# A change to a kernel

A Trainium2 kernel in Tile. Each change is traced through the code before it is run; then its result is given, and at the end why.

## The inputs

From the reference program:

~~~python
D_MODEL = 1024
BATCH = 1
SEQ = 256
DEPTH = 2
MLA_HEADS = 6
MLA_Q_RANK = 384
MLA_KV_RANK = 256
MLA_NOPE = 64
MLA_ROPE = 32
MLA_QK = MLA_NOPE + MLA_ROPE
MLA_V = 64
DIFF_HEADS = 4
DIFF_QK = 64
DIFF_V = 2 * DIFF_QK
GQA_HEADS = 6
GQA_KV_HEADS = 2
GQA_GROUP = GQA_HEADS // GQA_KV_HEADS
GQA_DIM = 64
GRID_W = 64
Q_BLOCK = 128
ROPE_THETA = 10000.0
EPS = 1e-6
FFN_HIDDEN = -(-(8 * D_MODEL) // (3 * 256)) * 256
IN_SIZES = [
    MLA_Q_RANK, MLA_KV_RANK, MLA_ROPE,
    DIFF_HEADS * 2 * DIFF_QK, DIFF_HEADS * 2 * DIFF_QK, DIFF_HEADS * DIFF_V,
    GQA_HEADS * GQA_DIM, GQA_KV_HEADS * GQA_DIM, GQA_KV_HEADS * GQA_DIM,
]
IN_WIDTH = sum(IN_SIZES)
IN_OFFSETS = [int(v) for v in np.cumsum(IN_SIZES)[:-1]]
MIX_WIDTH = MLA_HEADS * MLA_V + DIFF_HEADS * DIFF_V + GQA_HEADS * GQA_DIM
HEAD_DIM = 64
NA_HEADS = 8
NA_WIDTH = NA_HEADS * HEAD_DIM
NA_KH_MAX = 8
NA_KW = 16
NA_QCOLS = 16
NA_KCOLS = NA_QCOLS + NA_KW
SW_HEADS = 8
SW_KV_HEADS = 2
SW_WINDOW = 128
def setup_inputs(seed=0):
    out = dict(first_inputs(seed))
    for name, value in second_inputs(seed + 1).items():
        if name != "x":
            out[name + "_2"] = value
    return out
def setup_inputs(seed=0):
    import zlib
    import numpy as np
    out = dict(_drawn_inputs(seed))
    spreads = {}
    factors = {'mla_q_norm': 8.0,
     'mla_kv_norm': 8.0,
     'mla_q_gain': 8.0,
     'mla_k_gain': 8.0,
     'diff_q_gain': 4.109,
     'diff_k_gain': 3.832,
     'diff_out_gain': 4.325,
     'gqa_q_gain': 8.0,
     'gqa_k_gain': 8.0,
     'ffn_norm': 3.022,
     'emb_ln_g_2': 7.748,
     'emb_ln_b_2': 7.743,
     'b_gate_2': 34.288,
     'na_rpb_2': 8.0,
     'sw_sink_2': 64.0}
    for name, (base, spread) in spreads.items():
        noise = np.random.default_rng([zlib.crc32(name.encode()), seed]).standard_normal(out[name].shape)
        drawn = base * np.exp(spread * noise) if base else spread * noise
        out[name] = __import__('jax').numpy.asarray(drawn.astype(out[name].dtype))
    for name, factor in factors.items():
        out[name] = (out[name] * factor).astype(out[name].dtype)
    return out
~~~

## The kernel

This version passes the check below. Parts that the changes do not touch are left out, as marked.

~~~python
import math
from contextlib import ExitStack
import numpy as np
import concourse.bacc as bacc
import concourse.bass as bass
import concourse.tile as tile
from concourse import mybir
from concourse.bass_utils import run_bass_kernel_spmd
F32 = mybir.dt.float32
F32R = mybir.dt.float32r
I32 = mybir.dt.int32
AF = mybir.ActivationFunctionType
OP = mybir.AluOpType
AX = mybir.AxisListType.X
PSUM = bass.MemoryType.PSUM
D = 1024
L = 2
FF = 2816
FFE = 3584
NE = 8
EPS = 1e-6
LN_EPS = 1e-5
ALPHA = (2 * L) ** 0.25
NEG = -1e30
SLOTS = 128
# ... lines 26 to 47 left out
TABS = _o
CST_W = dict(ident=128, ltri=128, ones=128, iota=128, tie=64)
CST_O = {}
# ... lines 51 to 56 left out
UAHEAD = 9
W1 = (1.0, 0.75, 0.8, 1.0)
W2 = (1.12, 1.12)
class Feed:
    def __init__(self, nc, wsp, rings):
        self.nc, self.wsp, self.rings = nc, wsp, rings
        self.units, self.pieces = [], []
        self.raws, self.tiles = {}, {}
        self.nu = self.np = 0
    def plan(self, W, nk, c0, n, cap=1024, ring="r1", off=0):
# ... lines 67 to 70 left out
        for u in range(0, nk, kk):
            kn = min(kk, nk - u)
            self.units.append((W[u * 128:(u + kn) * 128, c0:c0 + n], kn, n, ring))
            for s in range(0, kn, sk):
                m = min(sk, kn - s)
                self.pieces.append((len(self.units) - 1, s, m, n))
                out.append((len(self.pieces) - 1, off + u + s, m))
        return out
    def load(self, upto):
        while self.nu < min(upto, len(self.units)):
            ap, kn, n, ring = self.units[self.nu]
            if ring not in self.rings:
                return
            raw = self.rings[ring].tile([128, kn, n], F32, name="raw", tag="raw")
            self.nc.sync.dma_start(raw, ap.rearrange("(k p) n -> p k n", p=128))
            self.raws[self.nu] = raw
            self.nu += 1
    def split(self, upto):
        while self.np < min(upto, len(self.pieces)):
            u, s, m, n = self.pieces[self.np]
            self.load(u + UAHEAD)
            if u not in self.raws:
                return
            raw = self.raws[u]
            hi = self.wsp.tile([128, m, n], F32R, name="whi", tag="whi")
            lo = self.wsp.tile([128, m, n], F32R, name="wlo", tag="wlo")
            self.nc.scalar.activation(hi, raw[:, s:s + m], AF.Copy)
            self.nc.vector.tensor_sub(lo, raw[:, s:s + m], hi.bitcast(F32))
# ... lines 99 to 103 left out
def drain(g):
    for _ in g:
        pass
class Fill:
    def __init__(self, gen):
        self.gen, self.spent, self.due, self.done, self.held = gen, 0.0, 0.0, set(), False
    def step(self):
# ... lines 111 to 115 left out
        if isinstance(c, str):
            self.done.add(c)
# ... lines 118 to 124 left out
        self.held = False
        self.due = max(self.due, self.spent)
    def drive(self, main, each):
        for _ in main:
# ... lines 129 to 131 left out
def build(tc, T, out, stop=None):
    with ExitStack() as ctx:
        _build(ctx, tc, T, out, stop)
def _build(ctx, tc, T, out, stop):
    nc = tc.nc
    V, S, P, G = nc.vector, nc.scalar, nc.tensor, nc.gpsimd
    cst = ctx.enter_context(tc.tile_pool(name="cst", bufs=1))
    ring = ctx.enter_context(tc.tile_pool(name="ring", bufs=5))
    wsp = ctx.enter_context(tc.tile_pool(name="wsp", bufs=5))
    sm = ctx.enter_context(tc.tile_pool(name="sm", bufs=4))
    rings = {"r1": ring}
    feed = Feed(nc, wsp, rings)
    X = cst.tile([128, 2, D], F32, name="X")
    xs = T["x"].rearrange("(t p) d -> p t d", p=128)
    nc.sync.dma_start(X[:, 0], xs[:, 0])
    cc = cst.tile([128, CSTS], F32, name="cc")
    S.dma_start(cc, T["cst"])
    nc.sync.dma_start(X[:, 1], xs[:, 1])
    C = {k: cc[:, CST_O[k]:CST_O[k] + w] for k, w in CST_W.items()}
    ident = C["ident"]
    cols = cst.tile([128, L, COLS], F32, name="cols")
    G.dma_start(cols, T["cols"])
    def col(l, k, i=0):
        o = COL_O[k] + i
        return cols[:, l, o:o + 1]
    def brow(dst, name, off, n):
        src = T[name]
        G.dma_start(dst, bass.AP(tensor=src.tensor, offset=src.offset + off, ap=[[0, 128], [1, n]]))
    rows = {}
    def row(l, k):
        return rows[l][:, ROW_O[k]:ROW_O[k] + ROW_W[k]]
    mhalf = cst.tile([128, 32], F32, name="mhalf")
    V.memset(mhalf, -0.5)
    def rsq(src, mul, add, name):
        shp = list(src.shape)
        n = int(np.prod(shp[1:]))
        t = sm.tile(shp, F32, name=name + "v", tag="rsqv")
        V.tensor_scalar(t, src, mul, add, op0=OP.mult, op1=OP.add)
        r = sm.tile(shp, F32, name=name, tag="rsqr")
        mh = mhalf[:, :n]
        if len(shp) == 3:
            mh = mh.rearrange("p (a b) -> p a b", a=shp[1])
        G.tensor_tensor(r, t, mh, op=OP.pow)
        return r
    def bc(ap, n):
        return ap[:, :, None].to_broadcast(list(ap.shape) + [n])
    def bc4(r, n):
        return r[:, :, :, None].to_broadcast(list(r.shape) + [n])
    def split_t(ps, hi, lo, g=None):
        if g is not None:
            S.activation(hi, ps, AF.Copy, scale=g)
            V.scalar_tensor_tensor(lo, ps, g, hi.bitcast(F32), op0=OP.mult, op1=OP.subtract)
        else:
# ... lines 185 to 196 stand in the diff
            return (act.tile([128, m, 256], F32R, name="th", tag="th", bufs=3),
                    act.tile([128, m, 256], F32R, name="tl", tag="tl", bufs=3))
        def xb_t(src, m, th, tl, t, g=None):
            ps = pp.tile([128, m, 128], F32, name="tps", tag="pp")
            for k in range(m):
                P.transpose(ps[:, k], src[:, k * 128:k * 128 + 128], ident)
            ts = slice(t * 128, t * 128 + 128)
            split_t(ps, th[:, :, ts], tl[:, :, ts], g)
        def xb(src, m, g=None):
            th, tl = tpair(m)
            for t in range(2):
                xb_t(src[:, t], m, th, tl, t, g)
            return th, tl
        def xgain(src, m, gain):
            th, tl = tpair(m)
            for k in range(m):
                ps = pp.tile([128, 256], F32, name="tps", tag="pp")
                for t in range(2):
                    P.transpose(ps[:, t * 128:t * 128 + 128], src[:, t, k * 128:k * 128 + 128], ident)
                split_t(ps, th[:, k], tl[:, k], gain(k))
            return th, tl
        def mm3(ps, xt, k, t, hi, lo, first, last):
            xh, xl = xt
            ts = slice(t * 128, t * 128 + 128)
            P.matmul(ps, xh[:, k, ts], hi, start=first, stop=False)
            P.matmul(ps, xh[:, k, ts], lo, start=False, stop=False)
            P.matmul(ps, xl[:, k, ts], hi, start=False, stop=last)
        def lin(xt, plan, n, evac, mid=None, at=8):
            nk = plan[-1][1] + plan[-1][2]
            cost = 6 * n / 2400
            ps = [pp.tile([128, n], F32, name="mmp", tag="pp") for _ in range(2)]
            if mid is None:
                for i, k0, m in plan:
                    hi, lo = feed.get(i)
                    for j in range(m):
                        k = k0 + j
                        for t in range(2):
                            mm3(ps[t], xt[k // 4], k % 4, t, hi[:, j], lo[:, j], k == 0, k == nk - 1)
# ... lines 235 to 238 left out
            for t in range(2):
                for i, k0, m in plan:
                    hi, lo = feed.get(i, plan[0][0] + 5)
                    for j in range(m):
# ... lines 243 to 245 left out
                        mm3(ps[t], xt()[k // 4], k % 4, t, hi[:, j], lo[:, j], k == 0, k == nk - 1)
# ... lines 247 to 250 left out
        def lin_t(xbs, plans, evac, mid=None, at=4, after=None, before=None):
            ps = [[pp.tile([128, 512], F32, name="mmp", tag="pp") for _ in range(2)] for _ in range(2)]
            nb = len(plans)
            def mm(i, xt, t, k, hi, lo, m):
                for j in range(2):
                    js = slice(j * 512, j * 512 + 512)
                    mm3(ps[j][t], xt, k, t, hi[:, 0, js], lo[:, 0, js], i == 0 and k == 0, i == nb - 1 and k == m - 1)
            nxt = xbs[0]()
            for i, plan in enumerate(plans):
                cur = nxt
                m = len(plan)
                if i < nb - 1 and not (i == 0 and mid):
                    for q, (p, k, _) in enumerate(plan):
                        hi, lo = feed.get(p)
# ... lines 265 to 270 left out
                for t in range(2):
                    for q, (p, k, _) in enumerate(plan):
                        hi, lo = feed.get(p, plan[0][0] + 5)
# ... lines 274 to 289 left out
        def headsq(src, nh, d, name):
            o = sm.tile([128, 2, nh], F32, name=name, tag="hssq")
            m = nh if nh * d <= 512 else nh // 2
            for h in range(0, nh, m):
                j = hd.tile([128, 2, m, d], F32, name="hsq", tag="big")
                S.activation(j, src[:, :, h:h + m], AF.Square)
                V.tensor_reduce(o[:, :, h:h + m], j, axis=AX, op=OP.add)
            return o
        class Norm:
            def __init__(self, i, gname=None, goff=0):
                self.i = i
                self.g = tok([128, D], "ng")
                self.r, self.xg, self.st = [None, None], [None, None], [None, None]
                if i is None:
                    brow(self.g, gname, goff, D)
                else:
                    self.b = tok([128, D], "nb_")
                    brow(self.g, "lnrows", i * 2 * D, D)
                    brow(self.b, "lnrows", (i * 2 + 1) * D, D)
            def part(self, t, j):
                js = slice(j * 512, j * 512 + 512)
                if self.i is None:
                    if j == 0:
                        self.xg[t] = tok([128, D], "xg")
                        self.st[t] = sm.tile([128, 2], F32, name="xss", tag="xss")
                    V.tensor_mul(self.xg[t][:, js], X[:, t, js], self.g[:, js])
                    junk = hd.tile([128, 512], F32, name="junk", tag="big")
                    S.activation(junk, X[:, t, js], AF.Square, accum_out=self.st[t][:, j:j + 1])
                else:
                    if j == 0:
                        self.st[t] = sm.tile([128, 2, 6], F32, name="st", bufs=2)
                    V.bn_stats(self.st[t][:, j], X[:, t, js])
            def norm(self, t):
                if self.i is None:
                    o = sm.tile([128, 1], F32, name="xs1", tag="xs1")
                    V.tensor_add(o, self.st[t][:, 0:1], self.st[t][:, 1:2])
                    self.r[t] = rsq(o, 1.0 / D, EPS, "rx")
                    return
                mv = sm.tile([128, 2], F32, name="mv", bufs=2)
                V.bn_aggr(mv, self.st[t])
                r = rsq(mv[:, 1:2], 1.0, LN_EPS, "lnr")
                for j in range(2):
                    js = slice(j * 512, j * 512 + 512)
                    V.scalar_tensor_tensor(X[:, t, js], X[:, t, js], mv[:, 0:1], self.g[:, js],
                                           op0=OP.subtract, op1=OP.mult)
                for j in range(2):
                    js = slice(j * 512, j * 512 + 512)
                    V.scalar_tensor_tensor(X[:, t, js], X[:, t, js], r, self.b[:, js], op0=OP.mult, op1=OP.add)
            def xpose(self, t):
                if t == 0:
                    self.xt = [tpair(4), tpair(4)]
                src = X[:, t] if self.i is not None else self.xg[t]
                for b in range(2):
                    xb_t(src[:, b * 512:b * 512 + 512], 4, *self.xt[b], t)
            def resid(self, j, t, ps):
                js = slice(j * 512, j * 512 + 512)
                V.tensor_add(X[:, t, js], ps, X[:, t, js])
                self.part(t, j)
            def resid2(self, j, t, ps):
                js = slice(j * 512, j * 512 + 512)
                V.scalar_tensor_tensor(X[:, t, js], X[:, t, js], ALPHA, ps, op0=OP.mult, op1=OP.add)
                self.part(t, j)
        def qkT(q, k=None, kcol=None):
            ps = pp.tile([128, 2, 256], F32, name="qtp", tag="pp")
            srcs = [q] if k is None else [q, k]
            n, w = len(srcs), q(0).shape[-1]
# ... lines 356 to 366 left out
        def scores(q, qi, k, ki, rows_):
            sp = pp.tile([128, 2, 256], F32, name="sps", tag="pp")
            for t in range(2):
                ts = slice(t * 128, t * 128 + 128)
# ... lines 371 to 374 left out
        def softmax_e(sp, sc):
            mx = sm.tile([128, 2], F32, name="mx")
# ... lines 377 to 380 left out
            den = sm.tile([128, 2], F32, name="den")
# ... lines 382 to 387 left out
        def softmax_b(sp, bias, sink=None):
            e = hd.tile([128, 2, 258], F32, name="E2", tag="E", bufs=4)
            mx = sm.tile([128, 2], F32, name="mx")
# ... lines 391 to 398 left out
            den = sm.tile([128, 2], F32, name="den")
# ... lines 400 to 456 left out
        def rope(dst, src, tbl, nh, ng, f, pair=False):
# ... lines 458 to 515 left out
        PM = plan_moe(feed, T)
        def ffn(N, plan, M, evac, rstd):
            h = [tok([128, 2, n], "h") for _, n in FC]
            up, down = plan
            def hb(k0, m):
                th, tl = tpair(m)
                for t in range(2):
# ... lines 523 to 526 left out
                    ts = slice(t * 128, t * 128 + 128)
# ... lines 528 to 530 left out
            for ci, (c0, n) in enumerate(FC):
# ... lines 532 to 539 left out
                if ci == 0:
                    drain(lin(lambda: N.xt, up[ci][0], n, evg, lambda: N.xpose(1), 4 if rstd else 8))
                else:
                    drain(lin(N.xt, up[ci][0], n, evg))
                if ci == len(FC) - 1:
                    x0 = xbs[0]()
                drain(lin(N.xt, up[ci][1], n, evu))
            drain(lin_t([lambda: x0] + xbs[1:], down, evac, after=M.norm, before=lambda: M.xpose(0)))
# ... lines 548 to 550 left out
        def layer1(l, N):
# ... lines 552 to 562 left out
            def small():
                lv = row(l, "lam").rearrange("p (a b d) -> p a b d", a=2, b=2)
                lp = sm.tile([128, 2, 64], F32, name="lp", bufs=1)
                V.tensor_mul(lp, lv[:, :, 0], lv[:, :, 1])
                ls = sm.tile([128, 2], F32, name="ls", bufs=1)
                V.tensor_reduce(ls, lp, axis=AX, op=OP.add)
                le = sm.tile([128, 2], F32, name="le", bufs=1)
                S.activation(le, ls, AF.Exp)
                V.tensor_sub(nlam, le[:, 1:2], le[:, 0:1])
                V.tensor_scalar(nlam, nlam, 1.0, -linit, op0=OP.mult, op1=OP.add)
                V.tensor_mul(mcol, col(l, "gq"), col(l, "gk"))
                V.tensor_scalar(dcol, col(l, "dout"), 1.0 - linit, None, op0=OP.mult)
# ... lines 575 to 581 left out
            drain(lin(lambda: N.xt, p["gq"], 384, ev(gq), lambda: N.xpose(1), 4 if l else 8))
            drain(lin(N.xt, p["gkv"], 256, ev(gkv)))
# ... lines 584 to 594 left out
            drain(lin(N.xt, p["cq"], 384, ev(cq)))
# ... lines 596 to 620 left out
            st = {}
# ... lines 622 to 691 left out
            def msm(h):
                return lambda o: softmax_e(scores(o, 0, o, 1, slice(0, 96)), st["sq"][h // 3][:, :, h % 3])
# ... lines 694 to 697 left out
            oss = sm.tile([128, 2, 4], F32, name="oss", bufs=1)
            def dqk(h):
                hs = slice(h * 128, h * 128 + 128)
                return lambda: qkT(lambda t: st["dq"][:, t, hs], lambda t: st["dk"][:, t, hs])
            def dsm(h):
                def f(o):
                    es = [softmax_e(scores(o, 0, o, 1, slice(m * 64, m * 64 + 64)),
                                    st["sdq"][:, :, h * 2 + m]) for m in range(2)]
                    (e0, r0), (e1, r1) = es
                    c1_ = sm.tile([128, 2], F32, name="c1_")
                    V.tensor_scalar(c1_, r1, nlam, None, op0=OP.mult)
                    for t in range(2):
                        V.tensor_scalar(e0[:, t], e0[:, t], r0[:, t:t + 1], None, op0=OP.mult)
                        V.scalar_tensor_tensor(e0[:, t], e1[:, t], c1_[:, t:t + 1], e0[:, t], op0=OP.mult, op1=OP.add)
                    return e0, None
                return f
            def dfin(h):
                mh = mixb[:, :, h * 128:h * 128 + 128]
                def f(o, _):
                    j = hd.tile([128, 2, 128], F32, name="oj", tag="PT")
                    for t in range(2):
                        S.activation(j[:, t], o[:, t], AF.Square, accum_out=oss[:, t, h:h + 1])
                    S.activation(mh, o, AF.Copy)
                    ro = rsq(oss[:, :, h], 1.0 / 128, EPS, "ro")
                    V.tensor_mul(mh, mh, bc(ro, 128))
                return f
            heads = [Head(dqk(h), dsm(h), lambda k, h=h: st["dv"][:, k, h * 128:h * 128 + 128], 128, dfin(h))
# ... lines 725 to 729 left out
            M = st["M"] = Norm(None, "ffn", l * D)
            drain(st["wo"])
            return M
        def mixer(l, N):
            p = P2[l]
            def evs(dst, sc=1.0):
                def f(t, ps):
                    S.activation(dst[:, t], ps, AF.Copy, scale=sc)
                return f
            sq = tok([128, 2, 4, 2, 64], "sqp")
            def evq(t, ps):
                S.activation(sq[:, t].rearrange("p i v d -> p v i d"), ps.rearrange("p (v i d) -> p v i d", v=2, i=4),
                             AF.Copy, scale=0.125)
            skv = tk2([128, 2, 256], "skv")
            nq, nk = tok([128, 2, 512], "nq"), tok([128, 2, 512], "nk")
            drain(lin(lambda: N.xt, p["sq"], 512, evq, lambda: N.xpose(1)))
            drain(lin(N.xt, p["skv"], 256, evs(skv)))
            swm = tk2([128, 2, 256], "swm")
            G.dma_start(swm, T["swm"])
            skr = act.tile([128, 2, 2, 64], F32, name="skr", tag="gkr")
            V.tensor_copy(skr, skv[:, :, :128].rearrange("p t (h d) -> p t h d", h=2))
            for src, nh in ((sq.rearrange("p t i v d -> p t (i v) d"), 8), (skr, 2)):
                a = src[:, :, :, :16]
                t1 = hd.tile([128, 2, nh, 16], F32, name="pr1", tag="big")
                t2 = hd.tile([128, 2, nh, 16], F32, name="pr2", tag="big")
                V.tensor_mul(t1, a, TB["sc"][:, :, None].to_broadcast([128, 2, nh, 16]))
                for hf in range(2):
                    V.tensor_mul(t2[:, :, :, hf * 8:hf * 8 + 8], src[:, :, :, 8 - hf * 8:16 - hf * 8],
                                 TB["ss"][:, :, None, hf * 8:hf * 8 + 8].to_broadcast([128, 2, nh, 8]))
                V.tensor_add(a, t1, t2)
            mixn, mixs = tok([128, 2, 512], "mixn"), tok([128, 2, 512], "mixs")
            gts = []
            def gates(c):
                bg = tk2([128, 512], "bg")
                brow(bg, "b_gate_2", l * 2048 + c * 512, 512)
                gt = tok([128, 2, 512], "gt")
                gts.append(gt)
                yield from lin(N.xt, p["g"][c], 512, lambda t, ps: V.tensor_add(gt[:, t], ps, bg))
            bx = {}
            def fill1():
                yield from lin(N.xt, p["nq"], 512, evs(nq, 0.125))
                yield from lin(N.xt, p["nk"], 512, evs(nk))
                yield "na"
                yield from lin(N.xt, p["nv"], 512, evs(nv))
# ... lines 774 to 781 left out
            for _ in range(3):
# ... lines 783 to 785 left out
            def fin(dst):
                return lambda o, rs: V.tensor_mul(dst, o, bc(rs, dst.shape[-1]))
            def sqk(i, v):
                def f():
                    if kT[0] is None:
                        kT[0] = qkT(lambda t: skr[:, t].rearrange("p h d -> p (h d)"))
                    if v == 0:
                        kT.append(qkT(lambda t: sq[:, t, i].rearrange("p v d -> p (v d)")))
                    return kT[-1]
                return f
            def ssm(h, v):
                return lambda o: softmax_b(scores(o, 0, kT[0], 0, slice(v * 64, v * 64 + 64)), swm,
                                           sink[:, l, h:h + 1])
# ... lines 799 to 801 left out
            nv = tok([128, 2, 512], "nv")
            fill.drive(pipe.run(heads), W2[0])
            qk = {}
            def nqk(pr, v):
                def f():
                    if v == 0:
                        ps_ = slice(pr * 128, pr * 128 + 128)
                        qk[pr] = qkT(lambda t: nq[:, t, ps_], lambda t: nk[:, t, ps_])
                    bias = hd.tile([128, 2, 256], F32, name="nab", tag="nab")
                    G.dma_start(bias, T["nab"][l, pr * 2 + v].rearrange("(t p) k -> p t k", p=128))
                    return qk[pr], bias
                return f
            def nsm(v):
                return lambda o: softmax_b(scores(o[0], 0, o[0], 1, slice(v * 64, v * 64 + 64)), o[1])
# ... lines 816 to 818 left out
            fill.until("na")
            fill.drive(pipe.run(heads[:4]), W2[1])
            fill.until("|nv")
            fill.drive(pipe.run(heads[4:]), W2[1])
            fill.drive(pipe.flush(), W2[1])
            while fill.step():
                pass
            for c in range(2, 4):
                S.activation(gts[c], gts[c], AF.Sigmoid)
            def ev_s(j, t, ps):
                V.tensor_mul(gts[2 + j][:, t], gts[2 + j][:, t], ps)
            def ev_n(j, t, ps):
                V.tensor_mul(gts[j][:, t], gts[j][:, t], ps)
                V.tensor_add(gts[j][:, t], gts[j][:, t], gts[2 + j][:, t])
            g = lin_t([lambda: bx["s"]], p["bs"], ev_s)
            for i, _ in enumerate(g):
                if i == 1:
                    bx["n"] = xb(mixn, 4)
                    if l == L - 1:
                        c2.close()
                        open_ring2()
                    for c in range(2):
                        S.activation(gts[c], gts[c], AF.Sigmoid)
            ut = [tpair(4) for _ in range(2)]
            def ux(b, t):
                xb_t(gts[b][:, t], 4, *ut[b], t)
            drain(lin_t([lambda: bx["n"]], p["bn"], ev_n, before=lambda: ux(0, 0)))
            def second():
                ux(1, 0)
                ux(1, 1)
                return ut[1]
            M = Norm(1 + 2 * l)
            drain(lin_t([lambda: ut[0], second], p["out"], M.resid2, mid=lambda: ux(0, 1), at=2, after=M.norm,
                        before=lambda: M.xpose(0)))
            return M
# ... lines 854 to 860 stand in the diff
        TB = {k: tab[:, :, TAB_O[k]:TAB_O[k] + w] for k, w in TAB_W.items()}
        sink = cst.tile([128, L, 8], F32, name="sink")
        brow(sink, "sink", 0, L * 8)
        for t in range(2):
            for j in range(2):
                N.part(t, j)
            N.norm(t)
        N.xpose(0)
        for l in range(L):
            M = layer1(l, N)
            N = Norm(None, "attn", D) if l == 0 else Norm(0)
            ffn(M, P1[l]["ffn"], N, N.resid, True)
            if stop == f"a{l}":
                return emit()
        if stop == "emb":
            N.xpose(1)
            return emit()
        for l in range(L):
            M = mixer(l, N)
            if stop == f"m{l}":
                M.xpose(1)
                return emit()
            if l == 0:
                N = Norm(2)
                ffn(M, P2[0]["ffn"], N, N.resid2, False)
# ... lines 886 to 942 stand in the diff
    Wg, Wu, Wd = T["moe_w_gate_2"], T["moe_w_up_2"], T["moe_w_down_2"]
    plans = {}
    n0 = len(feed.units)
# ... lines 946 to 952 stand in the diff
        plans["d", e, c] = plan(Wd[e, c * 512:c * 512 + 512], 4, 0, D)
    for i, (e, c) in enumerate(ORDER):
        plans["u", e, c] = [plan(W[e], 8, c * 512, 512) for W in (Wg, Wu)]
        if i:
# ... lines 957 to 1005 stand in the diff
                for t in range(2):
                    P.transpose(ps[:, j, t * 128:t * 128 + 128], Gm[:, t, j].bitcast(F32), ident)
            S.activation(GT, ps, AF.Copy)
            cs = mo.tile([128, 2], F32, name="cs", bufs=2)
            ps = pp.tile([128, 2], F32, name="csp", tag="pp")
            for j in range(2):
                for t in range(2):
                    P.matmul(ps[:, j:j + 1], Gm[:, t, j].bitcast(F32), comb[:, t, e0 + j:e0 + j + 1],
                             start=t == 0, stop=t == 1)
            V.tensor_copy(cs, ps)
            return xg, GT, cs
        disp = {}
# ... lines 1018 to 1024 stand in the diff
                for p, k0, m in plans["u", e, c][i]:
                    hi, lo = feed.get(p)
                    for j in range(m):
                        k = k0 + j
                        a, b = (x[k // 4][:, k % 4, o:o + SLOTS] for x in xg)
                        P.matmul(ps[:, i], a, hi[:, j], start=k == 0, stop=False)
                        P.matmul(ps[:, i], a, lo[:, j], start=False, stop=False)
                        P.matmul(ps[:, i], b, hi[:, j], start=False, stop=k == 7)
            sg = mo.tile([128, 512], F32, name="sg", bufs=2)
            S.activation(sg, ps[:, 0], AF.Silu)
            V.tensor_mul(sg, ps[:, 1], sg)
            return sg
        dn = {}
        def down(e, c, h):
            tp = pp.tile([128, 4, 128], F32, name="htp", tag="pp")
            for k in range(4):
                P.transpose(tp[:, k], h[:, k * 128:k * 128 + 128], ident)
            hh = mo.tile([128, 4, 128], F32R, name="hh", bufs=2)
            hl = mo.tile([128, 4, 128], F32R, name="hl", bufs=2)
            split_t(tp, hh, hl)
            if c == 0:
                dn[e] = dnp.tile([128, 2, 512], F32, name="dn")
            for p, k, _ in plans["d", e, c]:
                hi, lo = feed.get(p)
                st, sp = c == 0 and k == 0, c == NC - 1 and k == 3
                for j in range(2):
                    js = slice(j * 512, j * 512 + 512)
                    P.matmul(dn[e][:, j], hh[:, k], hi[:, 0, js], start=st, stop=False)
                    P.matmul(dn[e][:, j], hh[:, k], lo[:, 0, js], start=False, stop=False)
                    P.matmul(dn[e][:, j], hl[:, k], hi[:, 0, js], start=False, stop=sp)
            if c == NC - 1:
                _, GT, cs = disp[e // 2]
                yh = feed.wsp.tile([128, 2, 512], F32R, name="whi", tag="whi")
                yl = feed.wsp.tile([128, 2, 512], F32R, name="wlo", tag="wlo")
                for j in range(2):
                    split_t(dn[e][:, j], yh[:, j], yl[:, j], cs[:, e % 2:e % 2 + 1])
                for t in range(2):
                    g = GT[:, e % 2, t * 128:t * 128 + 128]
                    for j in range(2):
                        ps = pp.tile([128, 512], F32, name="yp", tag="pp")
                        P.matmul(ps, g, yh[:, j], start=True, stop=False)
                        P.matmul(ps, g, yl[:, j], start=False, stop=True)
                        V.tensor_add(Y[:, t, j * 512:j * 512 + 512], Y[:, t, j * 512:j * 512 + 512], ps)
# ... lines 1068 to 1100 stand in the diff
    c, s = np.cos(ang).astype(np.float32), np.sin(ang).astype(np.float32)
    return np.concatenate([c, c], 1), np.concatenate([-s, s], 1)
def _constants():
    p = np.arange(256)
    mc, ms = _rope_tab(p, 32, 10000.0)
    dc, ds = _rope_tab(p, 64, 10000.0)
    rc, rs = _rope_tab(p // 64, 32, 10000.0)
    cc, cs = _rope_tab(p % 64, 32, 10000.0)
    sc, ss = _rope_tab(p, 16, 500000.0)
    tab = np.concatenate([mc, ms, dc, ds, rc, cc, rs, cs, sc, ss], 1).astype(np.float32)
    tab = np.ascontiguousarray(tab.reshape(2, 128, TABS).transpose(1, 0, 2))
    i = np.arange(128)
    e = np.arange(NE)
    tie = np.broadcast_to((e[None, :] < e[:, None]).reshape(1, 64), (128, 64))
    cst = np.concatenate([np.eye(128), (i[:, None] < i[None, :]), np.ones((128, 128)),
                          np.broadcast_to(i[None], (128, 128)), tie], 1).astype(np.float32)
    q, k = p[:, None], p[None, :]
    swm = np.where(np.abs(q - k) <= 128, 0.0, NEG).astype(np.float32)
    swm = np.ascontiguousarray(swm.reshape(2, 128, 256).transpose(1, 0, 2))
    return tab, cst, swm
def _swap(a, f):
    n = a.shape[-1]
    return a.reshape(a.shape[:-1] + (n // (2 * f), 2, f))[..., ::-1, :].reshape(a.shape)
def _colmajor(a):
    n = a.shape[-1]
    m = -(-n // 128)
    b = np.zeros(a.shape[:-1] + (m * 128,), np.float32)
    b[..., :n] = a
    return np.moveaxis(b.reshape(a.shape[:-1] + (m, 128)), -1, 0)
def prepare(I):
    I = {k: np.asarray(v) for k, v in I.items()}
    tab, cst, swm = _constants()
    A = {}
    mq, mk = I["mla_q_gain"][:, 64:], I["mla_k_gain"][:, 64:]
    A["rows"] = np.concatenate([
        mq, _swap(mq, 16), mk, _swap(mk, 16),
# ... lines 1137 to 1139 left out
    A["sink"] = I["sw_sink_2"]
    pad = np.ones((L, 64), np.float32)
# ... lines 1142 to 1147 left out
    for l in range(L):
        lns += [(I["ln1_g_2"][l], I["ln1_b_2"][l]), (I["ln2_g_2"][l], I["ln2_b_2"][l])]
    A["lnrows"] = np.stack([np.stack(g) for g in lns])
# ... lines 1151 to 1154 left out
    st = np.clip(c - 8, 0, 48)
    ok = (c[None, :] >= st[:, None]) & (c[None, :] < st[:, None] + 16)
    A["nab"] = np.where(ok, I["na_rpb_2"][:, :, dr, dc], np.float32(NEG)).astype(np.float32)
    A["tab"], A["cst"], A["swm"] = tab, cst, swm
# ... lines 1159 to 1162 left out
    for k in ("ffn_w_gate_2", "ffn_w_up_2", "ffn_w_down_2", "moe_router_2", "moe_w_gate_2", "moe_w_up_2",
# ... lines 1164 to 1166 left out
def kernel(**inputs):
    A = prepare(inputs)
    nc = bacc.Bacc("TRN2", target_bir_lowering=False, num_devices=1)
    T = {k: nc.dram_tensor(f"{k}_dram", a.shape, mybir.dt.from_np(a.dtype), kind="ExternalInput").ap()
         for k, a in A.items()}
    out = nc.dram_tensor("out_0_dram", (256, D), F32, kind="ExternalOutput").ap()
    with tile.TileContext(nc) as tc:
        build(tc, T, out)
    res = run_bass_kernel_spmd(nc, [{f"{k}_dram": a for k, a in A.items()}], core_ids=[0])
    return res.results[0]["out_0_dram"].reshape(1, 256, D)
~~~

## The check

Each version is built for the chip and then run in the instruction-level simulator with its race detector on. The run must end, and the outputs must be finite and agree with the reference within bounds. A version can fail by a data race, a semaphore race, a deadlock, NaN or inf, wrong values, a read of memory that it has not written, or a refusal by the build. The simulator fills memory that was never written with NaN and refuses most reads of bytes that still belong to an earlier tile. Tile gives a tile its slot at its first write; tiles of one tag take their slots in the order in which the code first writes them, while other ready work may be reordered; a deadlock over slots is found when the kernel is built. The race detector takes semaphore waits and drains, with what follows from them, as order. Queue order serves between TensorE's matmuls and transposes, except in the row-tile case below; on another engine it does not order a compute instruction's write after an earlier compute instruction's read, whatever the distance. It also counts as data races, when nothing orders them, two engines on one PSUM bank and 32-partition quadrant, reads included; two matmuls from different row tiles of one tiling mode into one bank and quadrant; and two Pool instructions in which different Q7 cores both read or both write the same 16 partitions, the cores being counted from each operand's start partition. A wait on an engine's compute instruction covers its earlier compute instructions. Most reads of SBUF or PSUM bytes last written under another tensor's name are refused, padding included.

## Change 1, to the kernel above

~~~diff
--- before.py
+++ after.py
@@ -185,12 +185,14 @@
             S.activation(hi, ps, AF.Copy)
             V.tensor_sub(lo, ps, hi.bitcast(F32))
     with ExitStack() as c1:
-        act = c1.enter_context(tc.tile_pool(name="act", bufs=1))
+        tokp = c1.enter_context(tc.tile_pool(name="tokp", bufs=11))
+        c3 = c1.enter_context(ExitStack())
+        act = c3.enter_context(tc.tile_pool(name="act", bufs=1))
         c2 = c1.enter_context(ExitStack())
         hd = c2.enter_context(tc.tile_pool(name="hd", bufs=3, side="right"))
-        pp = c1.enter_context(tc.tile_pool(name="pp", bufs=8, space=PSUM))
+        pp = c3.enter_context(tc.tile_pool(name="pp", bufs=8, space=PSUM))
         def tok(shape, name):
-            return act.tile(shape, F32, name=name, tag="tok", bufs=11)
+            return tokp.tile(shape, F32, name=name, tag="tok")
         def tk2(shape, name):
             return act.tile(shape, F32, name=name, tag="tk2", bufs=5)
         def tpair(m):
@@ -854,7 +856,10 @@
         def emit():
             G.dma_start(out.rearrange("(t p) d -> p t d", p=128), X)
         def open_ring2():
-            rings["r2"] = ctx.enter_context(tc.tile_pool(name="ring2", bufs=5, side="right"))
+            rings["r2"] = c1.enter_context(tc.tile_pool(name="ring2", bufs=5, side="right"))
+        wr = cst.tile([128, 8, NE], F32, name="wr")
+        G.dma_start(wr, T["moe_router_2"].rearrange("(k p) e -> p k e", p=128))
+        C["wr"] = wr
         N = Norm(None, "attn", 0)
         tab = cst.tile([128, 2, TABS], F32, name="tab")
         G.dma_start(tab, T["tab"])
@@ -886,57 +891,7 @@
                 if stop == "b0":
                     N.xpose(1)
                     return emit()
-        M.xpose(1)
-        R = route(tc, nc, T, M.xt, C, cst, pp)
-    moe(ctx, tc, nc, T, out, X, R, C, sm, feed, split_t, rsq, PM)
-def route(tc, nc, T, xt, C, mo, pp):
-    V, S, P = nc.vector, nc.scalar, nc.tensor
-    wr = mo.tile([128, 8, NE], F32, name="wr")
-    S.dma_start(wr, T["moe_router_2"].rearrange("(k p) e -> p k e", p=128))
-    lp = pp.tile([128, 2, NE], F32, name="lgp", tag="pp")
-    for t in range(2):
-        ts = slice(t * 128, t * 128 + 128)
-        for k in range(8):
-            P.matmul(lp[:, t], xt[k // 4][0][:, k % 4, ts].bitcast(F32), wr[:, k], start=k == 0, stop=False)
-            P.matmul(lp[:, t], xt[k // 4][1][:, k % 4, ts].bitcast(F32), wr[:, k], start=False, stop=k == 7)
-    lg = mo.tile([128, 2, NE], F32, name="lg")
-    V.tensor_copy(lg, lp)
-    rank = mo.tile([128, 2, NE], F32, name="rank")
-    for t in range(2):
-        cmp = mo.tile([128, NE, NE], F32, name="cmp")
-        eq = mo.tile([128, NE, NE], F32, name="eq")
-        other = lg[:, t][:, None].to_broadcast([128, NE, NE])
-        mine = lg[:, t][:, :, None].to_broadcast([128, NE, NE])
-        V.tensor_tensor(cmp, other, mine, op=OP.is_gt)
-        V.tensor_tensor(eq, other, mine, op=OP.is_equal)
-        V.tensor_mul(eq, eq, C["tie"].rearrange("p (a b) -> p a b", a=NE))
-        V.tensor_add(cmp, cmp, eq)
-        V.tensor_reduce(rank[:, t], cmp, axis=AX, op=OP.add)
-    sel = mo.tile([128, 2, NE], F32, name="sel")
-    V.tensor_scalar(sel, rank, 1.5, None, op0=OP.is_lt)
-    mx = mo.tile([128, 2], F32, name="lmx")
-    V.tensor_reduce(mx, lg, axis=AX, op=OP.max)
-    comb = mo.tile([128, 2, NE], F32, name="comb")
-    V.tensor_sub(comb, lg, mx[:, :, None].to_broadcast([128, 2, NE]))
-    S.activation(comb, comb, AF.Exp)
-    V.tensor_mul(comb, comb, sel)
-    den = mo.tile([128, 2], F32, name="lden")
-    V.tensor_reduce(den, comb, axis=AX, op=OP.add)
-    V.reciprocal(den, den)
-    V.tensor_mul(comb, comb, den[:, :, None].to_broadcast([128, 2, NE]))
-    cp = pp.tile([128, 3, NE], F32, name="cntp", tag="pp")
-    P.matmul(cp[:, 0], C["ltri"], sel[:, 0], start=True, stop=True)
-    P.matmul(cp[:, 1], C["ones"], sel[:, 0], start=True, stop=False)
-    P.matmul(cp[:, 1], C["ltri"], sel[:, 1], start=False, stop=True)
-    P.matmul(cp[:, 2], C["ones"], sel[:, 0], start=True, stop=False)
-    P.matmul(cp[:, 2], C["ones"], sel[:, 1], start=False, stop=True)
-    pos = mo.tile([128, 3, NE], F32, name="pos")
-    V.tensor_copy(pos, cp)
-    cmax = mo.tile([128, 1], F32, name="cmax")
-    V.tensor_reduce(cmax, pos[:, 2], axis=AX, op=OP.max)
-    cmi = mo.tile([128, 1], I32, name="cmi")
-    V.tensor_copy(cmi, cmax)
-    return sel, comb, pos, cmi
+        moe(c1, c3, tc, T, out, X, M, C, cst, sm, tokp, tk2, act, pp, feed, split_t, rsq, PM)
 NC = FFE // 512
 ORDER = [(e, c) for e in range(NE) for c in range(NC)]
 def plan_moe(feed, T):
@@ -946,7 +901,7 @@
     def plan(W, nk, c0, n):
         out = []
         for k in range(0, nk, 2048 // n):
-            ring = "r2" if (len(feed.units) - n0) % 9 < 5 else "r3"
+            ring = "r2" if (len(feed.units) - n0) % 7 < 5 else "r3"
             out += feed.plan(W[k * 128:], 2048 // n, c0, n, 2048, ring, k)
         return out
     def down(e, c):
@@ -957,49 +912,109 @@
             down(*ORDER[i - 1])
     down(*ORDER[-1])
     return plans
-def moe(ctx, tc, nc, T, out, X, R, C, sm, feed, split_t, rsq, plans):
+def moe(ctx, c3, tc, T, out, X, M, C, cst, sm, tokp, tk2, act, pp, feed, split_t, rsq, plans):
+    nc = tc.nc
     V, S, P, G = nc.vector, nc.scalar, nc.tensor, nc.gpsimd
     ident = C["ident"]
-    sel, comb, pos, cmi = R
-    ring3 = ctx.enter_context(tc.tile_pool(name="ring3", bufs=4))
-    feed.rings["r3"] = ring3
+    def small(shape, name):
+        return cst.tile(shape, F32, name=name)
+    wh = cst.tile([128, 8, NE], F32R, name="wh")
+    wl = cst.tile([128, 8, NE], F32R, name="wl")
+    split_t(C["wr"], wh, wl)
+    Xs = [[tokp.tile([128, D], F32R, name="xs", tag="tok") for _ in range(2)] for _ in range(2)]
+    M.xpose(1)
+    for t in range(2):
+        S.activation(Xs[0][t], X[:, t], AF.Copy)
+    lt = pp.tile([NE, 256], F32, name="lgt", tag="pp")
+    for k in range(8):
+        xh, xl = (x[:, k % 4] for x in M.xt[k // 4])
+        P.matmul(lt, wh[:, k], xh, start=k == 0, stop=False)
+        P.matmul(lt, wh[:, k], xl, start=False, stop=False)
+        P.matmul(lt, wl[:, k], xh, start=False, stop=k == 7)
+    for t in range(2):
+        V.tensor_sub(Xs[1][t], X[:, t], Xs[0][t].bitcast(F32))
+    ls = cst.tile([NE, 256], F32, name="lgs")
+    S.activation(ls, lt, AF.Copy)
+    lp = pp.tile([128, 2, NE], F32, name="lgp", tag="pp")
+    for t in range(2):
+        P.transpose(lp[:, t], ls[:, t * 128:t * 128 + 128], ident[:NE, :NE])
+    lg = small([128, 2, NE], "lg")
+    V.tensor_copy(lg, lp)
+    cmp, eq = (tk2([128, 2, NE, NE], n) for n in ("cmp", "eq"))
+    other = lg[:, :, None, :].to_broadcast([128, 2, NE, NE])
+    mine = lg[:, :, :, None].to_broadcast([128, 2, NE, NE])
+    V.tensor_tensor(cmp, other, mine, op=OP.is_gt)
+    V.tensor_tensor(eq, other, mine, op=OP.is_equal)
+    V.tensor_mul(eq, eq, C["tie"].rearrange("p (a b) -> p a b", a=NE)[:, None].to_broadcast([128, 2, NE, NE]))
+    V.tensor_add(cmp, cmp, eq)
+    rank = small([128, 2, NE], "rank")
+    V.tensor_reduce(rank, cmp, axis=AX, op=OP.add)
+    sel = small([128, 2, NE], "sel")
+    V.tensor_scalar(sel, rank, 1.5, None, op0=OP.is_lt)
+    cp = pp.tile([128, 3, NE], F32, name="cntp", tag="pp")
+    P.matmul(cp[:, 0], C["ltri"], sel[:, 0], start=True, stop=True)
+    P.matmul(cp[:, 1], C["ones"], sel[:, 0], start=True, stop=False)
+    P.matmul(cp[:, 1], C["ltri"], sel[:, 1], start=False, stop=True)
+    P.matmul(cp[:, 2], C["ones"], sel[:, 0], start=True, stop=False)
+    P.matmul(cp[:, 2], C["ones"], sel[:, 1], start=False, stop=True)
+    pos = small([128, 3, NE], "pos")
+    V.tensor_copy(pos, cp)
+    comb = small([128, 2, NE], "comb")
+    cmi = cst.tile([128, 1], I32, name="cmi")
+    Y = X
+    def weights():
+        mx = small([128, 2], "lmx")
+        V.tensor_reduce(mx, lg, axis=AX, op=OP.max)
+        V.tensor_sub(comb, lg, mx[:, :, None].to_broadcast([128, 2, NE]))
+        S.activation(comb, comb, AF.Exp)
+        V.tensor_mul(comb, comb, sel)
+        den = small([128, 2], "lden")
+        V.tensor_reduce(den, comb, axis=AX, op=OP.add)
+        V.reciprocal(den, den)
+        V.tensor_mul(comb, comb, den[:, :, None].to_broadcast([128, 2, NE]))
+        cmax = small([128, 1], "cmax")
+        V.tensor_reduce(cmax, pos[:, 2], axis=AX, op=OP.max)
+        V.tensor_copy(cmi, cmax)
+        for t in range(2):
+            S.activation(Y[:, t], X[:, t], AF.Copy, scale=ALPHA)
     ring = feed.rings["r1"]
+    def gather(e0, iota, pp):
+        Gm = tokp.tile([128, 2, 2, SLOTS], F32R, name="Gm", tag="tok")
+        for j in range(2):
+            e = e0 + j
+            for t in range(2):
+                V.tensor_scalar(Gm[:, t, j], iota, pos[:, t, e:e + 1], sel[:, t, e:e + 1],
+                                op0=OP.is_equal, op1=OP.mult)
+        pool, tag = (ring, "raw") if e0 % 4 else (tokp, "tok")
+        xg = [[pool.tile([128, 4, 2 * SLOTS], F32R, name="xg", tag=tag) for _ in range(2)] for _ in range(2)]
+        for i in range(2):
+            for k in range(0, 8, 2):
+                ps = pp.tile([128, 2, 256], F32, name="xgp", tag="pp")
+                for j in range(2):
+                    for t in range(2):
+                        P.matmul(ps[:, j], Xs[i][t][:, (k + j) * 128:(k + j) * 128 + 128],
+                                 Gm[:, t].rearrange("p e s -> p (e s)"), start=t == 0, stop=t == 1)
+                dst = xg[i][k // 4][:, k % 4:k % 4 + 2]
+                if k % 4:
+                    V.tensor_copy(dst, ps)
+                else:
+                    S.activation(dst, ps, AF.Copy)
+        return Gm, xg
+    first = gather(0, C["iota"], pp)
+    c3.close()
+    feed.rings["r3"] = ctx.enter_context(tc.tile_pool(name="ring3", bufs=2))
+    feed.load(feed.nu + UAHEAD)
     mo = ctx.enter_context(tc.tile_pool(name="mo", bufs=1))
     gu = ctx.enter_context(tc.tile_pool(name="gu", bufs=2, space=PSUM))
     dnp = ctx.enter_context(tc.tile_pool(name="dnp", bufs=1, space=PSUM))
     pp = ctx.enter_context(tc.tile_pool(name="pp2", bufs=2, space=PSUM))
-    Xh = mo.tile([128, 2, D], F32R, name="Xh")
-    Xl = mo.tile([128, 2, D], F32R, name="Xl")
-    for t in range(2):
-        S.activation(Xh[:, t], X[:, t], AF.Copy)
-        V.tensor_sub(Xl[:, t], X[:, t], Xh[:, t].bitcast(F32))
-    Y = X
-    for t in range(2):
-        V.tensor_scalar(Y[:, t], X[:, t], ALPHA, None, op0=OP.mult)
     def experts(base):
         iota = C["iota"]
         if base:
             iota = mo.tile([128, SLOTS], F32, name="iota2")
             V.tensor_scalar(iota, C["iota"], float(base), None, op0=OP.add)
-        def dispatch(e0):
-            Gm = mo.tile([128, 2, 2, SLOTS], F32R, name="Gm")
-            for j in range(2):
-                e = e0 + j
-                for t in range(2):
-                    V.tensor_scalar(Gm[:, t, j], iota, pos[:, t, e:e + 1], sel[:, t, e:e + 1],
-                                    op0=OP.is_equal, op1=OP.mult)
-            if e0 % 4:
-                xg = [[ring.tile([128, 4, 2 * SLOTS], F32R, name="xg", tag="raw") for _ in range(2)] for _ in range(2)]
-            else:
-                xg = [[mo.tile([128, 4, 2 * SLOTS], F32R, name="xg", bufs=4) for _ in range(2)] for _ in range(2)]
-            for src, dst, eng in ((Xh, xg[0], 0), (Xl, xg[1], 1)):
-                for k in range(0, 8, 2):
-                    ps = pp.tile([128, 2, 256], F32, name="xgp", tag="pp")
-                    for j in range(2):
-                        for t in range(2):
-                            P.matmul(ps[:, j], src[:, t, (k + j) * 128:(k + j) * 128 + 128],
-                                     Gm[:, t].rearrange("p e s -> p (e s)"), start=t == 0, stop=t == 1)
-                    S.activation(dst[k // 4][:, k % 4:k % 4 + 2], ps, AF.Copy)
+        def dispatch(e0, got=None):
+            Gm, xg = got or gather(e0, iota, pp)
             GT = mo.tile([128, 2, 256], F32R, name="GT", bufs=2)
             ps = pp.tile([128, 2, 256], F32, name="gtp", tag="pp")
             for j in range(2):
@@ -1018,7 +1033,7 @@
         if base:
             plans.update(plan_moe(feed, T))
         def up(e, c):
-            xg, _, _ = disp[e // 2]
+            xg = disp[e // 2][0]
             o = (e % 2) * SLOTS
             ps = gu.tile([128, 2, 512], F32, name="gup")
             for i in range(2):
@@ -1068,33 +1083,42 @@
         pend = None
         for e, c in ORDER:
             if e == 0 and c == 0:
-                disp[0] = dispatch(0)
+                disp[0] = (first[1],) if not base else dispatch(0)
             if e % 2 and c == NC - 2 and e < NE - 1:
                 disp[e // 2 + 1] = dispatch(e + 1)
             h = up(e, c)
+            if not base and e == 0 and c == 0:
+                weights()
+                disp[0] = dispatch(0, first)
             if pend is not None:
                 down(*pend)
             pend = (e, c, h)
+        if not base:
+            for j in range(2):
+                gb.append(tokp.tile([128, D], F32, name="gb", tag="tok"))
+                src = T["lnrows"]
+                S.dma_start(gb[j], bass.AP(tensor=src.tensor, offset=src.offset + (8 + j) * D,
+                                           ap=[[0, 128], [1, D]]))
         down(*pend)
+    gb = []
     experts(0)
     rv = nc.values_load(cmi[0:1, 0:1], min_val=0, max_val=256)
     with tc.If(rv > SLOTS):
         experts(SLOTS)
-    mv = sm.tile([128, 2, 2], F32, name="mv", bufs=2)
     for t in range(2):
         st = sm.tile([128, 2, 6], F32, name="st", bufs=2)
         for j in range(2):
             V.bn_stats(st[:, j], Y[:, t, j * 512:j * 512 + 512])
-        V.bn_aggr(mv[:, t], st)
-    r = rsq(mv[:, :, 1], 1.0, LN_EPS, "lnr")
-    gb = mo.tile([128, 2, D], F32, name="gb2", tag="Xh")
-    src = T["lnrows"]
-    S.dma_start(gb, bass.AP(tensor=src.tensor, offset=src.offset + 4 * 2 * D, ap=[[0, 128], [1, 2 * D]]))
-    for t in range(2):
-        V.tensor_scalar(Y[:, t], Y[:, t], mv[:, t, 0:1], r[:, t:t + 1], op0=OP.subtract, op1=OP.mult)
-        V.tensor_mul(Y[:, t], Y[:, t], gb[:, 0])
-        V.tensor_add(Y[:, t], Y[:, t], gb[:, 1])
-        nc.sync.dma_start(out[t * 128:t * 128 + 128], Y[:, t])
+        mv = sm.tile([128, 2], F32, name="mv", bufs=2)
+        V.bn_aggr(mv, st)
+        r = rsq(mv[:, 1:2], 1.0, LN_EPS, "lnr")
+        for j in range(2):
+            js = slice(j * 512, j * 512 + 512)
+            V.scalar_tensor_tensor(Y[:, t, js], Y[:, t, js], mv[:, 0:1], gb[0][:, js], op0=OP.subtract, op1=OP.mult)
+        for j in range(2):
+            js = slice(j * 512, j * 512 + 512)
+            V.scalar_tensor_tensor(Y[:, t, js], Y[:, t, js], r, gb[1][:, js], op0=OP.mult, op1=OP.add)
+            nc.sync.dma_start(out[t * 128:t * 128 + 128, js], Y[:, t, js])
 def _rope_tab(pos, dim, theta):
     inv = (1.0 / (np.float32(theta) ** (np.arange(0, dim, 2, dtype=np.float32) / np.float32(dim)))).astype(np.float32)
     ang = pos.astype(np.float32)[:, None] * inv[None, :]
~~~

### Trace

1. The hunks in order.
- Hunk 1: the "tok" tiles move to a new pool `tokp` (bufs=11). `act` and PSUM pool `pp` move under `c3`, so they can close early.
- Hunk 2: `ring2` is entered on `c1`. `wr` is loaded early by `G.dma_start` into `cst`.
- Hunk 3: `route` is removed and `moe` is called inside `c1`.
- Hunk 4: weight units go to r2/r3 by `% 7 < 5` instead of `% 9 < 5`.
- Hunk 5: new tiles `wh`, `wl`, `Xs`, `lt`, `ls`, `cmp`, `eq`; new functions `weights()` and `gather()`; `c3.close()`; `ring3` bufs=2; an early `feed.load`.
- Hunk 6: `up` reads `disp[e // 2][0]`.
- Hunk 7: `first` serves pair 0, `weights()` runs after `up(0,0)`, `gb` becomes two "tok" tiles, and the final norm runs per `t` in halves.

2. Pool order. Left side opens `tokp`, `act`; `c3.close()` frees `act` and `pp`; then `ring3` and `mo` open above `tokp`. On the right, `c2.close()` frees `hd` before `ring2` opens. `c1` exits in reverse: pp2, dnp, gu, mo, ring3, ring2, the emptied c2 and c3, tokp. Each side closes last-opened first. PSUM after the close: `gu` 2×2 banks, `dnp` 2, `pp2` 2×1 = 8 banks.

3. Space. A "tok" slot is 4096 B: `[128, D]`, `[128,2,512]`, `xg` 4·256·4 = 4096, `Gm` 2·2·128·4 = 2048. `tokp` keeps 11×4 = 44 KiB through the MoE. A unit of 2048 fp32 is 8 KiB, so `ring3` falls from 32 to 16 KiB. `mo` loses `Xh`, `Xl` (16 KiB), `xg` (16 KiB) and `Gm` (2 KiB). Net: +44 −16 −34 = −6 KiB. Before the close, `cst` gains `wh`, `wl` (256 B each) and `ls` (1 KiB), and loses `cmp`, `eq`. The full total needs lines that are left out.

4. Router logits. `wh[:, k]` is [128, 8], `xh` is `th[:, k%4]` = [128, 256], so `lt` = [8, 256], 1 KiB per partition, one bank. There is one group: `start=k == 0` on the first of 24 matmuls, stop on the last. It sums wh·xh + wh·xl + wl·xh, the same three terms as `mm3`. `M.xpose(0)` filled t=0 in the mixer's `before`, and `M.xpose(1)` fills t=1 here, ahead of the matmuls. The norm after mixer 1 is `Norm(3)`, a layernorm, so `src = X[:, t]` and `xg[t]` is not needed. `split_t(C["wr"], ...)` reads SBUF on Scalar and Vector, which is legal for both. The operands are float32r with M=8; the PSUM page of the Trainium skill says such matmuls clear only the quadrants written, here partitions 0-31 of the tile's own bank.

5. Transpose back. `ls[:, t*128:...]` is [8, 128], `ident[:8, :8]` matches K=8, and `lp[:, t]` is [128, 8]. Both transposes start at partition 0, so they use one row tile. Each overwrites its own 8 columns, and the second clears bits, not data. `lg[p, t, e]` is the logit of token t·128+p, as before.

6. Rank. `other[p,t,a,b] = lg[b]`, `mine = lg[a]`, `tie[a,b] = b < a`, and the reduce over X sums b. This equals the old per-t form with three free dims. `cmp`, `eq` are 512 B "tk2" tiles whose last readers precede `c3.close()`. The count matmuls are unchanged.

7. Is X scaled before `Xs` takes it? `Xs[0][t]` and `Xs[1][t]` are written from X at the top of `moe`. `S.activation(Y[:, t], X[:, t], AF.Copy, scale=ALPHA)` comes later in `weights()`, and Tile orders it after the Vector reads of X. It runs once, under `not base`. The first add into Y is at `down(0, 6)`, far later. `experts(SLOTS)` gathers from the unscaled `Xs`, which is what it needs.

8. Reads before writes. `comb` is first read in `dispatch(0, first)`, directly after `weights()`. `cmi` is written in `weights()` and loaded after `experts(0)`. `up(0,0)` takes `(first[1],)[0]` = xg; later `dispatch` returns `xg, GT, cs`, so `[0]` is xg again. `up`'s `xg[i][k // 4][:, k % 4]` is filled by `dst = xg[i][k // 4][:, k % 4:k % 4 + 2]`: k=0 → block 0 slots 0:2, k=2 → 2:4, k=4 → block 1 slots 0:2, k=6 → 2:4. All are covered.

9. "tok" slots, in write order. Indices: Xs 0-3, Gm0 4, xg0 5-8, Gm2 9 (xg2 on "raw"), Gm4 10, xg4 11-14, Gm6 15, gb 16-17. Would strict rotation make tile 11 wait on the long-lived `Xs`? Slots come from the free pool, so the live count decides. At `dispatch(4)`, issued at e=3, c=5: Xs 4, Gm4 1, xg4 4 = 9; xg0 had its last reader at `up(1,6)`. At `dispatch(6)` (e=5, c=5): Xs 4, xg4 4, Gm6 1 = 9. At the end: Xs 4 + gb 2 = 6. Inside the `If`: Xs 4 + gb 2 + Gm 1 + xg 4 = 11 for e0=0. At `dispatch(2)`, Gm0 has no readers left, so 6 + xg0 4 + Gm2 = 11. At `dispatch(4)`: 6 + Gm4 + xg4 = 11, with xg0 and Gm2 done. The count meets bufs=11 and does not exceed it. At entry, the mixer's tiles have earlier readers only; `M.g`, `M.b` finish at `M.norm`.

10. Weight rings. r2 has 5 slots and r3 has 2, 7 in all, with `UAHEAD = 9`. A load of unit n waits for unit n−7 to be split: units 0-4 r2, 5-6 r3, 7-11 r2. Unit 7 needs unit 0's splits, which need unit 0's DMA, issued earlier on the queue. Generally splits of u need load u, which needs splits of u−7; the chain points backward. `load` issues only DMAs on sync, and Tile gives each slot at scheduling. The output DMAs on sync come after all loads. Before `ring3` exists, `if ring not in self.rings: return` stops at unit 5. `feed.get` is left out.

11. Final norm. `lnrows` row offsets 8·D and 9·D equal the old `4 * 2 * D` pair: gain, then bias. (Y − mean)·g·r + b equals the old form. `mv[:, 0:1]` and `r` are [128,1] scalars. `gb` is loaded before the `If` and not refilled. Each output DMA writes its own half, four disjoint blocks covering [256, 1024].

12. New engine neighbours. `V.tensor_copy(dst, ps)` and `S.activation(dst, ps)` read different `ps` tiles, and two live tiles never share a bank. `ls` is read from `lt` by Scalar alone. The Vector copy rounds values that are already float32r, passed through a 0/1 matrix. The `wr` DMA on GpSimd has 32-byte rows, 1024 descriptors in all.

13. Weighing. No step led to a failure. The riskiest points are the "tok" count of exactly 11 inside the `If`, closed by `bufs=11` with `Gm` released after its transposes and `cs` matmuls, and lookahead 9 over 7 ring slots, closed by the backward chain in step 10. A build deadlock or refusal of the M=8 float32r matmul remains possible. The forecast is a pass.

Verdict before the run: it passes the check (chance of passing: 66 in 100).

### Result

The version deadlocked.

~~~text
DeadlockException: Deadlock detected!
Tile Gm_20492 (needed by I-20489, BassTileConditionalBlock from kernel.py::1106) is waiting for a slot of tag 'tok' of pool 'tokp' (bufs=11); only 6 of that tag's slots are held (by gb_20408, gb_20410, xs_11792, xs_11793, xs_11794, xs_11795), but this control-flow block can't start until as many are free as its body uses.
If the tiles on a line above must be live at the same time, raise bufs= for their tag or give some of them another tag.
  line 1197, in kernel: with tile.TileContext(nc) as tc:
~~~

## Trying a fix

The message says the `If` block needs more free "tok" slots than `bufs=11` leaves beside the 6 held by four `xs` and two `gb`. Change 1 moved `Gm` and the `e0 % 4 == 0` `xg` tiles onto `tokp`. The body creates 4 `Gm` and 8 such `xg`, 12 tiles; a live peak of `Gm` plus four `xg`, 5, would fit, so the block is likely charged with more, perhaps capped at all 11. `Xs` must stay live, since the body gathers from it. A repair must keep body tiles off "tok". The body's `Gm` goes to `mo`, 2 KiB; its `xg` goes to "raw" of `ring`, unheld there. That ring has 5 slots, so the second pass must dispatch each pair only after the previous pair's last `up`. Raising `bufs` would cost 4 KiB a slot.

~~~diff
--- before.py
+++ after.py
@@ -979,6 +979,7 @@
             S.activation(Y[:, t], X[:, t], AF.Copy, scale=ALPHA)
     ring = feed.rings["r1"]
-    def gather(e0, iota, pp):
-        Gm = tokp.tile([128, 2, 2, SLOTS], F32R, name="Gm", tag="tok")
+    def gather(e0, iota, pp, base=0):
+        gpool, gtag = (mo, "Gm") if base else (tokp, "tok")
+        Gm = gpool.tile([128, 2, 2, SLOTS], F32R, name="Gm", tag=gtag)
         for j in range(2):
             e = e0 + j
@@ -986,5 +987,5 @@
                 V.tensor_scalar(Gm[:, t, j], iota, pos[:, t, e:e + 1], sel[:, t, e:e + 1],
                                 op0=OP.is_equal, op1=OP.mult)
-        pool, tag = (ring, "raw") if e0 % 4 else (tokp, "tok")
+        pool, tag = (ring, "raw") if base or e0 % 4 else (tokp, "tok")
         xg = [[pool.tile([128, 4, 2 * SLOTS], F32R, name="xg", tag=tag) for _ in range(2)] for _ in range(2)]
         for i in range(2):
@@ -1015,5 +1016,5 @@
             V.tensor_scalar(iota, C["iota"], float(base), None, op0=OP.add)
         def dispatch(e0, got=None):
-            Gm, xg = got or gather(e0, iota, pp)
+            Gm, xg = got or gather(e0, iota, pp, base)
             GT = mo.tile([128, 2, 256], F32R, name="GT", bufs=2)
             ps = pp.tile([128, 2, 256], F32, name="gtp", tag="pp")
@@ -1085,5 +1086,7 @@
             if e == 0 and c == 0:
                 disp[0] = (first[1],) if not base else dispatch(0)
-            if e % 2 and c == NC - 2 and e < NE - 1:
+            if base and e and e % 2 == 0 and c == 0:
+                disp[e // 2] = dispatch(e)
+            if not base and e % 2 and c == NC - 2 and e < NE - 1:
                 disp[e // 2 + 1] = dispatch(e + 1)
             h = up(e, c)
~~~

The body then writes no "tok" tile, so the held `xs` and `gb` cannot block it. Each `xg` set waits only for `up` calls already issued, and `GT` and `cs` keep two slots for the delayed `down`. `mo` grows by 2 KiB against the roughly 6 KiB that step 3 counts as saved. Remaining risks are the true space total, a data race or wrong values that the deadlock hid, and another tag that the block finds held. Chance of passing: 80 in 100.

The patched version passed the check.

The run confirms that the block can start once the second pass writes no "tok" tile; the patched version was not run on a chip. It cures the shortage but gives up the second pass's early dispatch of the next pair. No printed value shows whether `rv > SLOTS` held in the run, so the pass does not show that the patched body gave right values. The message shows that the body claimed more than the 5 free slots; whether it claimed all 11, as "perhaps capped at all 11" supposes, stays unproven. "A repair must keep body tiles off "tok"" is too strong: the message asks only for enough free slots.

## Why change 1 failed

The deciding rule comes from the message: a control-flow block can't start until enough slots of a tag are free at its entry for what its body claims, and here, with six slots held (by four `xs` and two `gb`), too few were. How the build arrives at the body's number is not printed.

In the printed code before the change, no tag on which the body allocates new tiles was also held across the `If`: `Xh` and `Xl`, which live across the `If`, had tags of their own in `mo`, apart from `Gm` and `xg`, and `gb` took the tag of `Xh` only after the `If`.

On a chip. The build stops while the instructions are being ordered, so no program exists and nothing reaches a chip.

The trace in hindsight. Step 9 visited the place and closed it wrongly: "Slots come from the free pool, so the live count decides" and "The count meets bufs=11 and does not exceed it." It assumed that tiles inside `tc.If` take and return slots one by one, as in straight code, and that `Gm` and xg0 are released in time within the block. The `If` body is scheduled as one unit, so the question was what is held outside against what the body may claim at entry. The sums 4 + 2 + 1 + 4 = 11 and 6 + 4 + 1 = 11 are correct as live counts, but a live count does not show that the block can start. Step 13 named this as a top risk and still called it closed.

To carry over. When a change puts tiles that live across a `tc.If` on the same tag as tiles allocated in its body, compare the slots free at block entry with what the body may claim; a peak live count equal to `bufs` does not show that the block can start. If the body writes no more tiles of that tag than are free at entry, there is no shortage. More tiles than that are a warning, not proof of a deadlock: the body of the kernel before the change writes eight `xg` tiles on four slots of `mo`, none held at entry, and that kernel passed.
